# Reworked semaphore ordering: GLA score masking on VectorE, standalone waits before some instructions, and feed-forward PSUM and buffer hand-offs

A Trainium2 kernel in raw Bass, reviewed for correctness before it was run.

## The reference

~~~python
import jax, jax.numpy as jnp
from jax import lax
import numpy as np
D_MODEL = 1024
BATCH = 1
SEQ = 2048
DEPTH = 1
MEM_LEN = 256
GLA_HEADS = 4
GLA_DK = D_MODEL // 16
GLA_DV = D_MODEL // 8
GLA_KW = GLA_HEADS * GLA_DK
GLA_WIDTH = GLA_HEADS * GLA_DV
GLA_GATE_RANK = 16
GLA_TAU = 16.0
GLA_CHUNK = 64
CONV_CH = D_MODEL // 4
CONV_WIDTH = 3
XA_HEADS = 4
XA_DH = D_MODEL // 16
XA_WIDTH = XA_HEADS * XA_DH
MIX_WIDTH = GLA_WIDTH + CONV_CH + XA_WIDTH
IN_SIZES = (GLA_KW, GLA_KW, GLA_WIDTH, GLA_WIDTH, GLA_GATE_RANK,
            CONV_CH, CONV_CH, CONV_CH, XA_WIDTH)
IN_COLS = sum(IN_SIZES)
D_FF = 4 * D_MODEL
LN_EPS = 1e-5
RMS_EPS = 1e-6
kernel_name = "hybrid_gla_shortconv_memxattn_deepnorm"
def layer_norm(x, g, b):
    xf = x.astype(jnp.float32)
    mu = jnp.mean(xf, axis=-1, keepdims=True)
    var = jnp.mean(jnp.square(xf - mu), axis=-1, keepdims=True)
    y = (xf - mu) * lax.rsqrt(var + LN_EPS)
    return (y * g.astype(jnp.float32) + b.astype(jnp.float32)).astype(x.dtype)
def rms_norm(x, g):
    xf = x.astype(jnp.float32)
    y = xf * lax.rsqrt(jnp.mean(jnp.square(xf), axis=-1, keepdims=True) + RMS_EPS)
    return y * g.astype(jnp.float32)
def gla_chunked(q, k, v, log_a):
    B, S, H, dk = q.shape
    dv = v.shape[-1]
    C = GLA_CHUNK
    N = S // C
    def to_chunks(t):
        return t.astype(jnp.float32).reshape(B, N, C, H, t.shape[-1]).transpose(1, 0, 3, 2, 4)
    qc, kc, vc, ac = to_chunks(q), to_chunks(k), to_chunks(v), to_chunks(log_a)
    causal = jnp.tril(jnp.ones((C, C), dtype=bool))
    def step(state, inp):
        q_, k_, v_, a_ = inp
        b = jnp.cumsum(a_, axis=2)
        o_inter = jnp.einsum('bhck,bhkv->bhcv', q_ * jnp.exp(b), state)
        diff = b[:, :, :, None, :] - b[:, :, None, :, :]
        decay = jnp.exp(jnp.where(causal[:, :, None], diff, -jnp.inf))
        scores = jnp.einsum('bhik,bhjk,bhijk->bhij', q_, k_, decay)
        o_intra = jnp.einsum('bhij,bhjv->bhiv', scores, v_)
        b_last = b[:, :, -1:, :]
        k_dec = k_ * jnp.exp(b_last - b)
        state = (jnp.exp(b_last[:, :, 0, :])[..., None] * state
                 + jnp.einsum('bhck,bhcv->bhkv', k_dec, v_))
        return state, o_inter + o_intra
    s0 = jnp.zeros((B, H, dk, dv), jnp.float32)
    _, o = lax.scan(step, s0, (qc, kc, vc, ac))
    return o.transpose(1, 0, 3, 2, 4).reshape(B, S, H, dv)
def causal_short_conv(u, w):
    width = w.shape[0]
    S = u.shape[1]
    up = jnp.pad(u, ((0, 0), (width - 1, 0), (0, 0)))
    return sum(up[:, i:i + S, :] * w[i] for i in range(width))
def memory_cross_attention(q, mk, mv):
    s = jnp.einsum('bshd,bmhd->bhsm', q, mk).astype(jnp.float32) * (q.shape[-1] ** -0.5)
    p = jax.nn.softmax(s, axis=-1).astype(mv.dtype)
    return jnp.einsum('bhsm,bmhd->bshd', p, mv)
def hybrid_mixer(h, mem, w_in, w_gate_up, b_gate, conv_w, gla_norm_g, w_mem_kv, w_out):
    B, S, _ = h.shape
    z = h @ w_in
    offsets = [int(o) for o in np.cumsum(IN_SIZES)[:-1]]
    q, k, v, g, a_low, c_b, c_c, c_h, xq = jnp.split(z, offsets, axis=-1)
    q = q.reshape(B, S, GLA_HEADS, GLA_DK) * (GLA_DK ** -0.5)
    k = k.reshape(B, S, GLA_HEADS, GLA_DK)
    v = v.reshape(B, S, GLA_HEADS, GLA_DV)
    log_a = jax.nn.log_sigmoid((a_low @ w_gate_up + b_gate).astype(jnp.float32)) / GLA_TAU
    log_a = log_a.reshape(B, S, GLA_HEADS, GLA_DK)
    o = gla_chunked(q, k, v, log_a)
    o = rms_norm(o, gla_norm_g).astype(h.dtype)
    y_gla = (o * jax.nn.silu(g.reshape(B, S, GLA_HEADS, GLA_DV))).reshape(B, S, GLA_WIDTH)
    y_conv = c_b * causal_short_conv(c_c * c_h, conv_w)
    M = mem.shape[1]
    mk, mv = jnp.split(mem @ w_mem_kv, 2, axis=-1)
    y_xa = memory_cross_attention(xq.reshape(B, S, XA_HEADS, XA_DH),
                                  mk.reshape(B, M, XA_HEADS, XA_DH),
                                  mv.reshape(B, M, XA_HEADS, XA_DH)).reshape(B, S, XA_WIDTH)
    return jnp.concatenate([y_gla, y_conv, y_xa], axis=-1) @ w_out
def setup_inputs(seed: int = 0) -> dict:
    key = jax.random.key(seed)
    ks = jax.random.split(key, 20)
    f32 = jnp.float32
    beta = (8.0 * DEPTH) ** -0.25
    def nrm(k, shape, scale):
        return jax.random.normal(k, shape, f32) * scale
    L = DEPTH
    return {
        "x": jax.random.normal(ks[0], (BATCH, SEQ, D_MODEL), f32),
        "mem": jax.random.normal(ks[1], (BATCH, MEM_LEN, D_MODEL), f32),
        "w_in": nrm(ks[2], (L, D_MODEL, IN_COLS), D_MODEL ** -0.5),
        "w_gate_up": nrm(ks[3], (L, GLA_GATE_RANK, GLA_KW), GLA_GATE_RANK ** -0.5),
        "b_gate": nrm(ks[4], (L, GLA_KW), 0.1),
        "conv_w": nrm(ks[5], (L, CONV_WIDTH, CONV_CH), CONV_WIDTH ** -0.5),
        "gla_norm_g": 1.0 + nrm(ks[6], (L, GLA_DV), 0.02),
        "w_mem_kv": nrm(ks[7], (L, D_MODEL, 2 * XA_WIDTH), D_MODEL ** -0.5),
        "w_out": nrm(ks[8], (L, MIX_WIDTH, D_MODEL), beta * MIX_WIDTH ** -0.5),
        "ln1_g": 1.0 + nrm(ks[9], (L, D_MODEL), 0.02),
        "ln1_b": nrm(ks[10], (L, D_MODEL), 0.02),
        "w_ff1": nrm(ks[11], (L, D_MODEL, D_FF), D_MODEL ** -0.5),
        "w_ff2": nrm(ks[12], (L, D_FF, D_MODEL), beta * D_FF ** -0.5),
        "ln2_g": 1.0 + nrm(ks[13], (L, D_MODEL), 0.02),
        "ln2_b": nrm(ks[14], (L, D_MODEL), 0.02),
    }
def reference(x, mem, w_in, w_gate_up, b_gate, conv_w, gla_norm_g, w_mem_kv, w_out,
              ln1_g, ln1_b, w_ff1, w_ff2, ln2_g, ln2_b):
    alpha = (2.0 * DEPTH) ** 0.25
    for l in range(DEPTH):
        mix = hybrid_mixer(x, mem, w_in[l], w_gate_up[l], b_gate[l], conv_w[l],
                           gla_norm_g[l], w_mem_kv[l], w_out[l])
        x = layer_norm(alpha * x + mix, ln1_g[l], ln1_b[l])
        ff = jnp.square(jax.nn.relu(x @ w_ff1[l])) @ w_ff2[l]
        x = layer_norm(alpha * x + ff, ln2_g[l], ln2_b[l])
    return x
_drawn_inputs = setup_inputs
def setup_inputs(seed=0):
    import zlib
    import numpy as np
    out = dict(_drawn_inputs(seed))
    spreads = {}
    factors = {'b_gate': 6.1,
     'gla_norm_g': 22.899,
     'ln1_g': 2.734,
     'ln1_b': 2.766,
     'ln2_g': 7.522,
     'ln2_b': 7.883,
     'mem': 3.957,
     'w_mem_kv': 3.886}
    for name, (base, spread) in spreads.items():
        noise = np.random.default_rng([zlib.crc32(name.encode()), seed]).standard_normal(out[name].shape)
        drawn = base * np.exp(spread * noise) if base else spread * noise
        out[name] = __import__('jax').numpy.asarray(drawn.astype(out[name].dtype))
    for name, factor in factors.items():
        out[name] = (out[name] * factor).astype(out[name].dtype)
    return out
~~~

## The kernel before

This version failed with a data race:

~~~text
RaceCondition: Single-core race (core 0)
WRITE(probs) without proper synchronization with prior op WRITE(probs) which is DVE instruction #71, but this WRITE is only synchronized with DVE instructions through #70.
Prior Instruction I-4208 : DVE TensorCopy wait:S[dve_step]>=10 out=[dt.float32@probs_set+64:[[256, 64], [1, 64]]] in=[dt.float32@sc0_set+384:[[512, 64], [1, 64]]] 
Current Instruction I-4209 : DVE CopyPredicated out=[dt.float32@probs_set+1:[[256, 128], [2, 64]]] in=[dt.uint8@masks_set:[[384, 128], [1, 64]], dt.float32@sc0_set:[[512, 128], [1, 64]]] 
~~~

Parts that the change does not touch are left out, as marked.

~~~python
from contextlib import ExitStack
import concourse.bass as bass
from concourse import mybir
F32 = mybir.dt.float32
F32R = mybir.dt.float32r
U8 = mybir.dt.uint8
ALU = mybir.AluOpType
ACT = mybir.ActivationFunctionType
AX_X = mybir.AxisListType.X
P = 128
BLK = 512
CH = 128
NCH = BLK // CH
LEVELS = [1, 2, 4, 8, 16, 32, 64]
DK, DV, HEADS = 64, 128, 4
RANK = 16
LN_EPS, RMS_EPS = 1e-5, 1e-6
ALPHA = 2.0 ** 0.25
TAU = 16.0
RAW = 2
RING = 4
J_OUT, J_Q, J_V, J_XQ = 0, 8, 12, 16
J_C0, J_H0, J_G0, J_G1, J_B0, J_C1, J_H1, J_B1, J_G2, J_G3 = range(18, 28)
GATE_TILE = [J_G0, J_G1, J_G2, J_G3]
SC_USES, OB_USES, AUX_USES = 20, 12, 23
ACT_STEPS_FIRST, ACT_STEPS = 4, 8
DVE_STEPS_FIRST, DVE_STEPS = 58, 66
K_ORDER = [0, 2, 3, 1]
def three_products(pe):
    def three(dst, a_hi, a_lo, b_hi, b_lo, first, last):
        pe.matmul(dst, a_hi, b_lo, start=first, stop=False)
        pe.matmul(dst, a_lo, b_hi, start=False, stop=False)
        return pe.matmul(dst, a_hi, b_hi, start=False, stop=last)
    return three
def hybrid_layer(nc, x, mem, w_in, w_gate_up, b_gate, conv_w, gla_norm_g, w_mem_kv, w_out,
                 ln1_g, ln1_b, w_ff1, w_ff2, ln2_g, ln2_b, normed, out):
    S, D = x.shape[1], x.shape[2]
    KT = D // P
    NBLK = S // BLK
    DFF = w_ff1.shape[2]
    M = mem.shape[1]
    HALF = S // 2
    NT = HALF // P
    NFB = DFF // (2 * P)
# ... lines 45 to 52 left out
    COL_Q, COL_V, COL_G = 0, 512, 1024
    COL_LOW = 1536
    COL_B, COL_C, COL_H, COL_XQ = 1552, 1808, 2064, 2320
    SLOT_COL = {J_Q: 0, J_Q + 1: 128, J_Q + 2: 256, J_Q + 3: 384, J_XQ: COL_XQ, J_XQ + 1: COL_XQ + 128,
# ... lines 57 to 65 left out
    with ExitStack() as ctx:
        def sb(name, shape, dt=F32):
            return ctx.enter_context(nc.sbuf_tensor(name, shape, dt))
        def sem(name):
            return ctx.enter_context(nc.semaphore(name))
# ... lines 71 to 124 left out
        main = [ctx.enter_context(nc.psum_tensor(f"main{i}", [P, 512], F32)) for i in range(RING)]
        sc = [ctx.enter_context(nc.psum_tensor(f"sc{i}", [P, 512], F32)) for i in range(2)]
        ob = ctx.enter_context(nc.psum_tensor("ob", [P, 512], F32))
        aux = ctx.enter_context(nc.psum_tensor("aux", [P, 512], F32))
# ... lines 129 to 158 left out
        class Steps:
            def __init__(self, eng, semaphore, base):
                self.eng, self.semaphore, self.base, self.count = eng, semaphore, base, 0
            def mark(self, ins):
                ins.then_inc(self.semaphore, 1)
                self.count += 1
            def settle(self):
                self.eng.wait_ge(self.semaphore, self.base + self.count)
        @block.sync
        def _(sp):
            def load(t, j, source):
                if not (isinstance(t, int) and slot_n(t, j) < RAW):
                    sp.wait_ge(lo_done, slot_n(t, j) - RAW + 1)
                shape = source.shape
                dst = raw[:, j % RAW, :].rearrange("p (k n) -> p k n", k=shape[1])
                sp.dma_start(dst, source).then_inc(raw_landed[j % RAW], 16)
            for i in range(4):
                src = wkv_v[:, :, P * i:P * i + P] if i < 2 else wkv_v[:, 4 * (i - 2):4 * (i - 2) + 4, 256:512]
                load(0, 4 + i, src)
            for j in range(J_Q, 28):
# ... lines 179 to 185 left out
        def _(pool):
# ... lines 187 to 202 left out
            pool.affine_select(out=ident[:, :], in_=ident[:, :], compare_op=ALU.not_equal, fill=1.0, base=0,
                               pattern=[[-1, P]], channel_multiplier=1).then_inc(const_done, 1)
            for l, s in enumerate(LEVELS[:6]):
                m = mask_f[:, l, :].rearrange("p (n w) -> p n w", w=s)
                pool.affine_select(out=m, in_=m, compare_op=ALU.is_ge, fill=0.0, base=0,
                                   pattern=[[-2 * s, 64 // s], [0, s]], channel_multiplier=1).then_inc(const_step, 1)
            pool.wait_ge(const_step, 9)
            for l, s in enumerate(LEVELS[:6]):
                m = mask_f[:, l, :].rearrange("p (n w) -> p n w", w=s)
                pool.affine_select(out=m, in_=m, compare_op=ALU.is_ge, fill=0.0, base=s - 1,
                                   pattern=[[2 * s, 64 // s], [0, s]], channel_multiplier=-1).then_inc(const_step, 1)
            pool.wait_ge(const_step, 15)
            pool.tensor_copy(masks[:, :, :], mask_f).then_inc(const_done, 1)
            pool.memset(mean_w[:, :], 1.0 / DV).then_inc(const_done, 1)
            pool.memset(k_lev[:, :, :], 0.0).then_inc(const_done, 1)
            pool.memset(state[:, :, :, :], 0.0).then_inc(const_done, 1)
            pool.memset(u[:, :, :], 0.0).then_inc(const_done, 1)
            pool.memset(eps_rms[:, :], RMS_EPS).then_inc(const_done, 1)
            pool.memset(eps_ln[:, :], LN_EPS).then_inc(const_done, 1)
            def load_x(t, j):
                pool.dma_start(rows[:, j, :], x_rows[bass.ds(BLK * t + P * j, P), :]).then_inc(x_landed[j], 16)
            def load_residual(t, j):
                pool.wait_ge(sc_done[0], SC_USES * t + 2 + j + 1)
                pool.wait_ge(sc_done[1], SC_USES * t + 2 + j + 1)
                pool.dma_start(rows[:, j, :], x_rows[bass.ds(BLK * (t - 1) + P * j, P), :]).then_inc(
                    res_landed[j], 16)
            def store_normed(t, j):
                pool.wait_ge(ln_out, 4 * (t - 1) + j + 1)
                pool.dma_start(normed[bass.ds(BLK * (t - 1) + P * j, P), :], rows[:, j, :]).then_inc(stored[j], 16)
            pool.wait_ge(sc_done[0], 2)
            pool.wait_ge(sc_done[1], 2)
            for j in range(4):
                load_x(0, j)
            with pool.Fori(1, NBLK) as t:
                for j in range(4):
                    pool.wait_ge(sc_done[0], SC_USES * (t - 1) + 2 + j + 1)
                    pool.wait_ge(sc_done[1], SC_USES * (t - 1) + 2 + j + 1)
                    pool.wait_ge(stored[j], 16 * (t - 1))
                    load_x(t, j)
                for j in range(4):
                    load_residual(t, j)
                for j in range(4):
                    store_normed(t, j)
            for j in range(4):
# ... lines 247 to 254 left out
        def _(pe):
            three = three_products(pe)
            def transposes(u_sc, j):
                for b in range(2):
                    pe.wait_ge(sc_free[b], u_sc)
                    for k in range(4):
                        src = rows[:, j, P * (4 * b + k):P * (4 * b + k) + P]
                        ins = pe.transpose(sc[b][:, P * k:P * k + P], src, ident[:, :])
                    ins.then_inc(sc_done[b], 1)
            def column_quarter(t, j, q):
# ... lines 265 to 300 left out
            def score(t, hp, c):
# ... lines 302 to 306 left out
                for e in range(2):
                    pe.wait_ge(sc_free[e], SC_USES * t + 2 + (4 if hp == 0 else 16) + c)
                    r = slice(64 * e, 64 * e + 64)
                    for l in range(7):
# ... lines 311 to 321 left out
            def attend(t, hp, c):
                tok = slice(CH * c, CH * c + CH)
                for e in range(2):
                    pe.wait_ge(sc_free[e], SC_USES * t + 2 + (4 if hp == 0 else 16) + c + 1)
                pe.wait_ge(ob_free, OB_USES * t + (0 if hp == 0 else 8) + c)
                aux_turn(t, 3 + 10 * hp + 2 * c + 1)
                if hp == 0:
# ... lines 329 to 339 left out
            def mean_square(t, hp):
                for e in range(2):
                    aux_turn(t, 3 + 10 * hp + 8 + e)
                    pe.wait_ge(sq_ready, 4 * t + 2 * hp + e + 1)
                    pe.matmul(aux[:, :], mean_w[:, :], rr[:, e, :], start=True, stop=True).then_inc(aux_done, 1)
            def xattn_score(t, j):
                if j == 0:
                    for i in range(2):
                        pe.wait_ge(main_free[i], turn(t, J_XQ) + 1)
                for e in range(2):
                    pe.wait_ge(sc_free[e], SC_USES * t + 2 + 8 + 2 * j)
                    for i in range(2):
                        ins = pe.matmul(sc[e][:, M * i:M * i + M], xqT[64 * e:64 * e + 64, i, P * j:P * j + P],
                                        mkT[64 * e:64 * e + 64, i, :], start=True, stop=True)
                    ins.then_inc(sc_done[e], 1)
            def xattn_transpose(t, j):
                pe.wait_ge(xp_ready, 4 * t + j + 1)
                for m in range(2):
                    pe.wait_ge(sc_free[m], SC_USES * t + 2 + 9 + 2 * j)
                    for h in range(4):
                        ins = pe.transpose(sc[m][:, P * h:P * h + P], xp[:, h, P * m:P * m + P], ident[:, :])
                    ins.then_inc(sc_done[m], 1)
            def xattn_attend(t, j):
                pe.wait_ge(sc_free[0], SC_USES * t + 2 + 10 + 2 * j)
                pe.wait_ge(sc_free[1], SC_USES * t + 2 + 10 + 2 * j)
                pe.wait_ge(ob_free, OB_USES * t + 4 + j)
                for h in range(4):
# ... lines 367 to 370 left out
            def mixer_block(t, with_out):
# ... lines 372 to 374 left out
                if with_out:
                    output_projection(t)
                pe.wait_ge(sc_free[0], SC_USES * t + 2 + 4)
                pe.wait_ge(sc_free[1], SC_USES * t + 2 + 4)
                aux_turn(t, 0)
                for k in range(KT):
# ... lines 381 to 417 left out
            transposes(1, 1)
            pe.wait_ge(sc_free[0], 2)
            pe.wait_ge(sc_free[1], 2)
            for i in range(2):
                pe.wait_ge(lo_done, i + 1)
# ... lines 423 to 455 left out
        def _(act):
# ... lines 457 to 467 left out
            def xT_part(n, uses, b, j):
                act.wait_ge(sc_done[b], uses + 1)
                act.activation(xT_hi[:, 4 * b:4 * b + 4, P * j:P * j + P],
                               sc[b][:, :].rearrange("p (k n) -> p k n", k=4), ACT.Copy).then_inc(xt_hi_done, 1)
            def gate_in(t, i):
                if i < 2 and isinstance(t, int) and t == 0:
# ... lines 474 to 495 left out
            def copy_o(t, hp, c):
                act.wait_ge(ob_done, OB_USES * t + (0 if hp == 0 else 8) + c + 1)
                if c == 0:
                    act.wait_ge(yraw_ready, 6 * t + 2 * hp)
                act.activation(oT[:, :, CH * c:CH * c + CH], ob[:, 0:2 * CH].rearrange("p (e n) -> p e n", e=2),
                               ACT.Copy).then_inc(ob_free, 1)
            def square(t, hp):
                act.wait_ge(on_ready, 4 * t + 2 * hp)
                act.wait_ge(ob_free, OB_USES * t + (0 if hp == 0 else 8) + 4)
                for e in range(2):
                    act.activation(rr[:, e, :], oT[:, e, :], ACT.Square).then_inc(sq_ready, 1)
# ... lines 507 to 512 left out
            def mixer_block(t, with_out, steps):
# ... lines 514 to 521 left out
                for i in range(4):
                    tile_done(t, J_Q + i)
                    dst = qT if i < 2 else kT
                    act.activation(dst[:, i % 2, :], main[(J_Q + i) % 4][:, :], ACT.Copy,
                                   scale=(DK ** -0.5 if i < 2 else 1.0)).then_inc(main_free[(J_Q + i) % 4], 1)
                    next_split(t, J_Q + i)
                    if i in (0, 2):
# ... lines 529 to 562 left out
                for j in range(4):
                    act.wait_ge(xmax_ready, 4 * t + j + 1)
                    for e in range(2):
                        act.wait_ge(sc_done[e], SC_USES * t + 2 + 8 + 2 * j + 1)
                        for i in range(2):
                            ins = act.activation(xp[:, 2 * i + e, :], sc[e][:, M * i:M * i + M], ACT.Exp,
                                                 bias=xnmax[:, 2 * e + i:2 * e + i + 1],
                                                 accum_out=xsum[:, 2 * i + e:2 * i + e + 1])
                        ins.then_inc(sc_free[e], 1)
                    if j == 0:
                        inverse_rms(t, 0, steps)
                    act.wait_ge(sc_done[0], SC_USES * t + 2 + 9 + 2 * j + 1)
                    act.activation(xpT[:, 0, :], sc[0][:, :], ACT.Copy).then_inc(sc_free[0], 1)
                    if j == 1:
                        exp_gate(t, 0, J_G0)
# ... lines 578 to 653 left out
        def _(dve):
# ... lines 655 to 665 left out
            def xT_part(n, b, j):
                dve.wait_ge(xt_hi_done, n + 1)
                dst = (slice(None), slice(4 * b, 4 * b + 4), slice(P * j, P * j + P))
                dve.tensor_tensor(xT_lo[dst], sc[b][:, :].rearrange("p (k n) -> p k n", k=4), xT_hi[dst].bitcast(F32),
                                  ALU.subtract).then_inc(sc_free[b], 1)
            def log_gates(t, steps):
                for hp in range(2):
                    dve.wait_ge(soft_ready, 2 * t + hp + 1)
                    steps.mark(dve.scalar_tensor_tensor(out=gate[:, hp, :], in0=gate[:, hp, :], scalar=0.0,
                                                        in1=rr[:, hp, :], op0=ALU.min, op1=ALU.subtract))
                for i in range(4):
                    dve.wait_ge(main_free[(J_Q + i) % 4], turn(t, J_Q + i) + 1)
            def cumulate(t, hp, steps):
                if hp == 1:
                    dve.wait_ge(ob_done, OB_USES * t + 4)
                steps.settle()
                for c in range(NCH):
                    steps.mark(dve.tensor_tensor_scan(q_dec[:, CH * c:CH * c + CH], ones[:, :],
                                                      gate[:, hp, CH * c:CH * c + CH], 0.0, ALU.mult, ALU.add))
                steps.settle()
                steps.mark(dve.tensor_copy(b_last[:, :], q_dec[:, CH - 1:BLK:CH]))
                steps.mark(dve.tensor_tensor(gate[:, hp, :], qT[:, hp, :], kT[:, hp, :], ALU.mult))
                steps.settle()
            def exponents_q(t, hp):
                for l, s in enumerate(LEVELS):
                    b = level_view(q_dec[:, :], s)
                    ref = b[:, :, s - 1:s].to_broadcast([P, BLK // (2 * s), s])
                    dve.tensor_tensor(q_lev[:, l, :].rearrange("p (n w) -> p n w", w=s), b[:, :, s:2 * s], ref,
                                      ALU.subtract)
            def k_side(l):
                s = LEVELS[l]
                return k_top[:, :, :] if l == 6 else level_view(k_lev[:, l - 1, :], s)[:, :, 0:s]
            def exponents_k(t, hp):
                for l in range(1, 7):
                    s = LEVELS[l]
                    b = level_view(q_dec[:, :], s)
                    ref = b[:, :, s - 1:s].to_broadcast([P, BLK // (2 * s), s])
# ... lines 703 to 705 left out
                                  q_dec[:, :].rearrange("p (c w) -> p c w", w=CH), ALU.subtract
                                  ).then_inc(expo_ready, 1)
            def decayed(t, hp):
                dve.wait_ge(exp_ready, 2 * t + hp + 1)
                for l, s in enumerate(LEVELS):
                    dst = q_lev[:, l, :].rearrange("p (n w) -> p n w", w=s)
                    dve.tensor_tensor(dst, dst, level_view(qT[:, hp, :], s)[:, :, s:2 * s], ALU.mult)
                    if l > 0:
                        dve.tensor_tensor(k_side(l), k_side(l), level_view(kT[:, hp, :], s)[:, :, 0:s], ALU.mult)
                dve.tensor_tensor(q_dec[:, :], q_dec[:, :], qT[:, hp, :], ALU.mult)
                dve.tensor_tensor(k_dec[:, :], k_dec[:, :], kT[:, hp, :], ALU.mult).then_inc(prep_ready, 1)
            def mask_scores(t, hp, c, steps):
                for e in range(2):
                    dve.wait_ge(sc_done[e], SC_USES * t + 2 + (4 if hp == 0 else 16) + c + 1)
                    steps.mark(dve.tensor_scalar(probs[:, e, :], ident[:, :], sc[e][:, 448:449], None, ALU.mult))
                for e in range(2):
                    steps.settle()
                    dve.tensor_copy(probs[0:64, e, 64:128], sc[e][0:64, 384:448])
                    for l, s in enumerate(LEVELS[:6]):
                        ins = dve.copy_predicated(level_view(probs[:, e, :], s)[:, :, s:2 * s],
                                                  masks[:, l, :].rearrange("p (n w) -> p n w", w=s),
                                                  sc[e][:, 64 * l:64 * l + 64].rearrange("p (n w) -> p n w", w=s))
                    ins.then_inc(sc_free[e], 1)
            def update_state(t, hp, c):
                dve.wait_ge(aux_done, AUX_USES * t + 3 + 10 * hp + 2 * c + 2)
                for e in range(2):
                    r = slice(64 * e, 64 * e + 64)
                    ins = dve.scalar_tensor_tensor(out=state[r, hp, e, :], in0=state[r, hp, e, :],
                                                   scalar=decay_last[r, c:c + 1], in1=aux[r, DV * e:DV * e + DV],
                                                   op0=ALU.mult, op1=ALU.add)
                ins.then_inc(aux_free, 1)
            def normalise_o(t, hp):
                for e in range(2):
                    dve.wait_ge(rms_ready, 4 * t + 2 * hp + e + 1)
                    dve.scalar_tensor_tensor(out=oT[:, e, :], in0=oT[:, e, :], scalar=rms_g[:, 0:1], in1=rr[:, e, :],
                                             op0=ALU.mult, op1=ALU.mult).then_inc(on_ready, 1)
            def silu(t, g, j, steps):
                use = (1, 2, 4, 5)[g]
                buf = gin[:, use % 2, :]
                dve.wait_ge(gin_ready, 4 * t + g + 1)
                steps.mark(dve.tensor_scalar(buf, buf, 1.0, None, ALU.add))
                steps.settle()
                steps.mark(dve.reciprocal(buf, buf))
                steps.settle()
                dve.tensor_tensor(buf, buf, main[j % 4][:, :], ALU.mult).then_inc(main_free[j % 4], 1)
            def gated(t, g, j):
# ... lines 752 to 760 left out
            def conv_input(t, ch, j, steps):
                steps.mark(dve.tensor_copy(u[:, ch, 0:2], u[:, ch, BLK:BLK + 2]))
                steps.settle()
                tile_done(t, j)
                c_tile = J_C0 if ch == 0 else J_C1
                dve.wait_ge(main_free[c_tile % 4], turn(t, c_tile) + 1)
                dve.tensor_tensor(u[:, ch, 2:BLK + 2], gin[:, ch, :], main[j % 4][:, :], ALU.mult
                                  ).then_inc(main_free[j % 4], 1)
            def conv(t, ch, j, steps):
                acc = y_raw[:, ch, :]
                h_tile = J_H0 if ch == 0 else J_H1
                dve.wait_ge(main_free[h_tile % 4], turn(t, h_tile) + 1)
                steps.mark(dve.tensor_scalar(acc, u[:, ch, 0:BLK], taps[:, ch, 0:1], None, ALU.mult))
                for w in (1, 2):
                    steps.settle()
                    steps.mark(dve.scalar_tensor_tensor(out=acc, in0=u[:, ch, w:w + BLK], scalar=taps[:, ch, w:w + 1],
                                                        in1=acc, op0=ALU.mult, op1=ALU.add))
                steps.settle()
                tile_done(t, j)
                dve.tensor_tensor(acc, acc, main[j % 4][:, :], ALU.mult).then_inc(yraw_ready, 1)
                dve.wait_ge(yraw_ready, 6 * t + 3 + ch)
                dve.tensor_copy(xmax[:, 0:1], main[j % 4][:, 0:1]).then_inc(main_free[j % 4], 1)
            def output_part(t, steps):
                for half in range(2):
                    for c in range(4):
                        if not (isinstance(t, int) and t == NBLK and half == 1):
                            next_split(t, 4 * half + c)
                    for c in range(4):
                        tile_done(t, 4 * half + c)
                        if half == 0:
                            dve.wait_ge(res_landed[c], 16 * t)
                        dst = rows[:, c, 512 * half:512 * half + 512]
                        dve.scalar_tensor_tensor(out=dst, in0=dst, scalar=ALPHA, in1=main[c][:, :],
                                                 op0=ALU.mult, op1=ALU.add).then_inc(main_free[c], 1)
                        if half == 1:
                            dve.wait_ge(main_free[c], turn(t, 4) + 1)
                            for i in range(2):
                                steps.mark(dve.bn_stats(stats[:, c, i, :], rows[:, c, 512 * i:512 * i + 512]))
                            steps.settle()
                            dve.bn_aggr(mvar[:, c, :], stats[:, c, :, :]).then_inc(ln_stats, 1)
                for c in range(4):
                    dve.wait_ge(ln_rstd, 4 * (t - 1) + c + 1)
                    dve.tensor_scalar(rows[:, c, :], rows[:, c, :], mvar[:, c, 0:1], rstd[:, c:c + 1],
                                      ALU.subtract, ALU.mult).then_inc(ln_out, 1)
            def softmax_max(t, j, steps):
                for e in range(2):
                    dve.wait_ge(sc_done[e], SC_USES * t + 2 + 8 + 2 * j + 1)
                    steps.mark(dve.tensor_reduce(xmax[:, 2 * e:2 * e + 2],
                                                 sc[e][:, :].rearrange("p (i m) -> p i m", i=2), AX_X, ALU.max))
                steps.settle()
                dve.tensor_scalar(xnmax[:, :], xmax[:, :], -1.0, None, ALU.mult).then_inc(xmax_ready, 1)
            def softmax_norm(t, j, steps):
                for e in range(2):
                    dve.wait_ge(sc_free[e], SC_USES * t + 2 + 8 + 2 * j + 1)
                steps.mark(dve.reciprocal(xrec[:, :], xsum[:, :]))
                steps.settle()
                for h in range(4):
                    ins = dve.tensor_scalar(xp[:, h, :], xp[:, h, :], xrec[:, h:h + 1], None, ALU.mult)
                ins.then_inc(xp_ready, 1)
            def mixer_block(t, with_out, steps):
# ... lines 821 to 845 left out
                for j in range(4):
# ... lines 847 to 855 left out
                    dve.wait_ge(sc_done[1], SC_USES * t + 2 + 9 + 2 * j + 1)
                    dve.tensor_copy(xpT[:, 1, :], sc[1][:, :]).then_inc(sc_free[1], 1)
                    if j in (1, 3):
                        g = j // 2
# ... lines 860 to 918 left out
def feed_forward(nc, normed, ln1_g, ln1_b, w1_v, w2_rows, ln2_g, ln2_b, out_rows, KT, HALF, NT, NFB):
    D = KT * P
    with ExitStack() as ctx:
        def sb(name, shape, dt=F32):
            return ctx.enter_context(nc.sbuf_tensor(name, shape, dt))
        def sem(name):
            return ctx.enter_context(nc.semaphore(name))
# ... lines 926 to 946 left out
        fm = [ctx.enter_context(nc.psum_tensor(f"fm{i}", [P, 512], F32)) for i in range(4)]
        fo = [ctx.enter_context(nc.psum_tensor(f"fo{i}", [P, 512], F32)) for i in range(4)]
# ... lines 949 to 965 left out
        def slot_n(hf, fb, s):
            return 4 * NFB * hf + 4 * fb + s
        def fm_turn(hf, fb):
            return (4 + NFB) * hf + 4 + fb
        def fm_n(hf, fb, i):
            return 4 * fm_turn(hf, fb) + i
        def fo_n(hf, fb, i):
            return 16 * NFB * hf + 16 * fb + i
        def h_n(hf, fb, i):
            return 4 * NFB * hf + 4 * fb + i
        @block.sync
        def _(sp):
            def load(hf, fb, first=False):
                for s in range(4):
# ... lines 980 to 987 left out
                    sp.dma_start(dst, src).then_inc(raw_landed[s], 16)
            load(0, 0, True)
            with sp.Fori(1, NFB) as fb:
                load(0, fb)
            with sp.Fori(0, NFB) as fb:
                load(1, fb)
        @block.gpsimd
        def _(pool):
# ... lines 996 to 1010 left out
            for hf in range(2):
# ... lines 1012 to 1015 left out
                for c in range(NT):
                    pool.wait_ge(fm_done, fm_n(hf, -4, 8 * (c // 4) + 8))
                    pool.wait_ge(init_step, 2 + NT * hf + c)
                    pool.tensor_tensor(acc[:, c, :], acc[:, c, :], g1_row[:, :], ALU.mult).then_inc(init_step, 1)
# ... lines 1020 to 1023 left out
                    pool.tensor_tensor(acc[:, c, :], acc[:, c, :], g2_row[:, :], ALU.mult).then_inc(scale_step, 1)
                    pool.wait_ge(scale_step, NT * hf + c + 1)
                    pool.tensor_tensor(acc[:, c, :], acc[:, c, :], b2_row[:, :], ALU.add).then_inc(out_ready, 1)
                    pool.wait_ge(out_ready, NT * hf + c + 1)
                    pool.dma_start(out_rows[HALF * hf + P * c:HALF * hf + P * c + P, :], acc[:, c, :]
                                   ).then_inc(out_stored[c], 16)
            for c in range(NT):
                pool.wait_ge(out_stored[c], 32)
        @block.tensor
        def _(pe):
            three = three_products(pe)
            def hidden(hf, fb):
                for i in range(4):
                    f, sb_ = i // 2, i % 2
                    pe.wait_ge(lo_done, slot_n(hf, fb, f) + 1)
                    pe.wait_ge(fm_free[i], fm_turn(hf, fb))
                    tok = slice(512 * sb_, 512 * sb_ + 512)
                    for k in range(KT):
                        col = slice(P * k, P * k + P)
                        ins = three(fm[i][:, :], w_hi[:, f, col], w_lo[:, f, col], xT_hi[:, k, tok], xT_lo[:, k, tok],
                                    k == 0, k == KT - 1)
                    ins.then_inc(fm_done, 1)
            def project(hf, fb):
                pe.wait_ge(lo_done, slot_n(hf, fb, 3) + 1)
                for i in range(16):
                    c, d = i // 2, i % 2
                    if i % 8 == 0:
                        pe.wait_ge(h_lo_ready, h_n(hf, fb, 2 + i // 8) + 1)
                    pe.wait_ge(fo_free[i % 4], 4 * NFB * hf + 4 * fb + i // 4)
                    tok = slice(P * c, P * c + P)
                    for f in range(2):
                        ins = three(fo[i % 4][:, :], h_hi[:, f, tok], h_lo[:, f, tok],
                                    w_hi[:, 2 + f, 512 * d:512 * d + 512], w_lo[:, 2 + f, 512 * d:512 * d + 512],
                                    f == 0, f == 1)
                    ins.then_inc(fo_done, 1)
            pe.wait_ge(const_done, 1)
            for hf in range(2):
                for i in range(16):
                    sb_, k = i // 8, i % 8
                    pe.wait_ge(fm_free[i % 4], fm_turn(hf, -4) + i // 4)
                    for c in range(4):
                        if k == 0:
                            pe.wait_ge(n_landed[4 * sb_ + c], 16 * (hf + 1))
                        ins = pe.transpose(fm[i % 4][:, P * c:P * c + P], acc[:, 4 * sb_ + c, P * k:P * k + P],
                                           ident[:, :])
                    ins.then_inc(fm_done, 1)
                pe.wait_ge(x_lo_ready, 16 * (hf + 1))
                with pe.Fori(0, NFB) as fb:
                    hidden(hf, fb)
                    project(hf, fb)
        @block.scalar
        def _(act):
            def split(hf, fb, s):
                act.wait_ge(raw_landed[s], 16 * (NFB * hf + fb + 1))
                if s < 2:
                    act.wait_ge(fm_done, fm_n(hf, fb - 1, 2 * s + 2))
                elif not (isinstance(fb, int) and hf == 0 and fb == 0):
                    act.wait_ge(fo_done, fo_n(hf, fb, 0))
                act.activation(w_hi[:, s, :], raw[:, s, :], ACT.Copy).then_inc(hi_done, 1)
            def hidden(hf, fb):
                for i in range(5):
                    if i < 4:
                        act.wait_ge(fm_done, fm_n(hf, fb, i) + 1)
                        act.wait_ge(hraw_ready, h_n(hf, fb, i) - 1)
                        act.activation(relu[:, i % 2, :], fm[i][:, :], ACT.Relu).then_inc(relu_ready, 1)
                    if i > 0:
                        f, sb_ = (i - 1) // 2, (i - 1) % 2
                        act.wait_ge(hraw_ready, h_n(hf, fb, i - 1) + 1)
                        act.activation(h_hi[:, f, 512 * sb_:512 * sb_ + 512], h_raw[:, (i - 1) % 2, :], ACT.Copy
                                       ).then_inc(h_hi_ready, 1)
            act.wait_ge(col_landed, 32)
            act.wait_ge(const_done, 2)
            for hf in range(2):
                for i in range(16):
                    sb_, k = i // 8, i % 8
                    act.wait_ge(fm_done, fm_n(hf, -4, i) + 1)
                    if i >= 2:
                        act.wait_ge(x_lo_ready, 16 * hf + i - 1)
                    elif hf == 1:
                        act.wait_ge(hraw_ready, h_n(1, 0, 0))
                    act.activation(relu[:, i % 2, :], fm[i % 4][:, :], ACT.Identity, scale=g1_col[:, k:k + 1],
                                   bias=b1_col[:, k:k + 1]).then_inc(fm_free[i % 4], 1)
                    act.wait_ge(fm_free[i % 4], fm_turn(hf, -4) + i // 4 + 1)
                    act.activation(xT_hi[:, k, 512 * sb_:512 * sb_ + 512], relu[:, i % 2, :], ACT.Copy
                                   ).then_inc(x_hi_ready, 1)
                if hf == 0:
                    split(0, 0, 0)
                    split(0, 0, 1)
                with act.Fori(0, NFB - 1) as fb:
                    split(hf, fb, 2)
                    split(hf, fb, 3)
                    hidden(hf, fb)
                    split(hf, fb + 1, 0)
                    split(hf, fb + 1, 1)
                split(hf, NFB - 1, 2)
                split(hf, NFB - 1, 3)
                hidden(hf, NFB - 1)
                if hf == 0:
                    split(1, 0, 0)
                    split(1, 0, 1)
                for c in range(NT):
                    act.wait_ge(ln_stats, NT * hf + c + 1)
                    act.activation(rstd[:, c:c + 1], mvar[:, c, 1:2], ACT.Ln, bias=eps_ln[:, :]).then_inc(ln_step, 1)
                    act.wait_ge(ln_step, NT * hf + c + 1)
                    act.activation(rstd[:, c:c + 1], rstd[:, c:c + 1], ACT.Exp, scale=-0.5).then_inc(ln_rstd, 1)
        @block.vector
        def _(dve):
            def split(hf, fb, s):
                dve.wait_ge(hi_done, slot_n(hf, fb, s) + 1)
                dve.tensor_tensor(w_lo[:, s, :], raw[:, s, :], w_hi[:, s, :].bitcast(F32), ALU.subtract
                                  ).then_inc(lo_done, 1)
            def hidden(hf, fb):
                for i in range(5):
                    if i < 4:
                        dve.wait_ge(relu_ready, h_n(hf, fb, i) + 1)
                        dve.scalar_tensor_tensor(out=h_raw[:, i % 2, :], in0=fm[i][:, :], scalar=0.0,
                                                 in1=relu[:, i % 2, :], op0=ALU.max, op1=ALU.mult
                                                 ).then_inc(hraw_ready, 1)
                    if i > 0:
                        f, sb_ = (i - 1) // 2, (i - 1) % 2
                        tok = slice(512 * sb_, 512 * sb_ + 512)
                        dve.wait_ge(h_hi_ready, h_n(hf, fb, i - 1) + 1)
                        dve.tensor_tensor(h_lo[:, f, tok], h_raw[:, (i - 1) % 2, :], h_hi[:, f, tok].bitcast(F32),
                                          ALU.subtract).then_inc(h_lo_ready, 1)
            def add(hf, fb, i):
                c, d = i // 2, i % 2
                dve.wait_ge(fo_done, fo_n(hf, fb, i) + 1)
                dst = acc[:, c, 512 * d:512 * d + 512]
                dve.tensor_tensor(dst, dst, fo[i % 4][:, :], ALU.add).then_inc(fo_free[i % 4], 1)
            def normalise(hf, c):
                dve.wait_ge(ln_rstd, NT * hf + c + 1)
                dve.tensor_scalar(acc[:, c, :], acc[:, c, :], mvar[:, c, 0:1], rstd[:, c:c + 1],
                                  ALU.subtract, ALU.mult).then_inc(ln_out, 1)
            for hf in range(2):
# ... lines 1158 to 1163 left out
                if hf == 0:
                    split(0, 0, 0)
                    split(0, 0, 1)
                with dve.Fori(0, NFB - 1) as fb:
                    split(hf, fb, 2)
                    split(hf, fb, 3)
# ... lines 1170 to 1173 left out
                    for i in range(16):
                        add(hf, fb, i)
                split(hf, NFB - 1, 2)
                split(hf, NFB - 1, 3)
                hidden(hf, NFB - 1)
                if hf == 0:
                    split(1, 0, 0)
                    split(1, 0, 1)
                for c in range(NT):
                    add(hf, NFB - 1, 2 * c)
                    add(hf, NFB - 1, 2 * c + 1)
                    for d in range(2):
                        i = 2 * c + d
                        dve.wait_ge(fo_free[i % 4], 4 * NFB * (hf + 1) - 4 + i // 4 + 1)
                        dve.bn_stats(stats[:, c, d, :], acc[:, c, 512 * d:512 * d + 512]).then_inc(stats_step, 1)
                    dve.wait_ge(stats_step, 2 * NT * hf + 2 * c + 2)
# ... lines 1190 to 1193 left out
_INS = ["x", "mem", "w_in", "w_gate_up", "b_gate", "conv_w", "gla_norm_g", "w_mem_kv", "w_out",
        "ln1_g", "ln1_b", "w_ff1", "w_ff2", "ln2_g", "ln2_b"]
def kernel(**inputs):
# ... lines 1197 to 1202 left out
    for name in _INS:
        a = _np.ascontiguousarray(inputs[name])
        arrays[f"in_{name}_dram"] = a
        args.append(nc.dram_tensor(f"in_{name}_dram", a.shape, _mybir.dt.from_np(a.dtype), kind="ExternalInput").ap())
    B, S, D = inputs["x"].shape
    args.append(nc.dram_tensor("normed_dram", (S, D), _mybir.dt.float32, kind="Internal").ap())
    args.append(nc.dram_tensor("out_0_dram", (B, S, D), _mybir.dt.float32, kind="ExternalOutput").ap())
# ... lines 1210 to 1213 left out
~~~

## The change

The masked assembly of the attention scores in `probs` is ordered step by step on VectorE. The diagonal comes first, then the 64-wide corner, then six predicated levels, with both heads handled at each level and the step counter raised to match. Waits in front of the Pool DMAs, the predicated copies and one `bn_aggr` are put on separate no-ops. In the feed-forward part, the reuse of the `fm` banks, the early weight splits of the second half and the `h_raw` double buffer each get a wait that counts exactly the events protecting them.

~~~diff
--- before.py
+++ after.py
@@ -23,9 +23,9 @@
 J_C0, J_H0, J_G0, J_G1, J_B0, J_C1, J_H1, J_B1, J_G2, J_G3 = range(18, 28)
 GATE_TILE = [J_G0, J_G1, J_G2, J_G3]
 SC_USES, OB_USES, AUX_USES = 20, 12, 23
 ACT_STEPS_FIRST, ACT_STEPS = 4, 8
-DVE_STEPS_FIRST, DVE_STEPS = 58, 66
+DVE_STEPS_FIRST, DVE_STEPS = 154, 162
 K_ORDER = [0, 2, 3, 1]
 def three_products(pe):
     def three(dst, a_hi, a_lo, b_hi, b_lo, first, last):
         pe.matmul(dst, a_hi, b_lo, start=first, stop=False)
@@ -219,16 +219,19 @@
             pool.memset(u[:, :, :], 0.0).then_inc(const_done, 1)
             pool.memset(eps_rms[:, :], RMS_EPS).then_inc(const_done, 1)
             pool.memset(eps_ln[:, :], LN_EPS).then_inc(const_done, 1)
             def load_x(t, j):
+                pool.nop(nofuse=True)
                 pool.dma_start(rows[:, j, :], x_rows[bass.ds(BLK * t + P * j, P), :]).then_inc(x_landed[j], 16)
             def load_residual(t, j):
                 pool.wait_ge(sc_done[0], SC_USES * t + 2 + j + 1)
                 pool.wait_ge(sc_done[1], SC_USES * t + 2 + j + 1)
+                pool.nop(nofuse=True)
                 pool.dma_start(rows[:, j, :], x_rows[bass.ds(BLK * (t - 1) + P * j, P), :]).then_inc(
                     res_landed[j], 16)
             def store_normed(t, j):
                 pool.wait_ge(ln_out, 4 * (t - 1) + j + 1)
+                pool.nop(nofuse=True)
                 pool.dma_start(normed[bass.ds(BLK * (t - 1) + P * j, P), :], rows[:, j, :]).then_inc(stored[j], 16)
             pool.wait_ge(sc_done[0], 2)
             pool.wait_ge(sc_done[1], 2)
             for j in range(4):
@@ -717,16 +720,22 @@
             def mask_scores(t, hp, c, steps):
                 for e in range(2):
                     dve.wait_ge(sc_done[e], SC_USES * t + 2 + (4 if hp == 0 else 16) + c + 1)
                     steps.mark(dve.tensor_scalar(probs[:, e, :], ident[:, :], sc[e][:, 448:449], None, ALU.mult))
-                for e in range(2):
+                steps.settle()
+                for e in range(2):
+                    steps.mark(dve.tensor_copy(probs[0:64, e, 64:128], sc[e][0:64, 384:448]))
+                for l, s in enumerate(LEVELS[:6]):
                     steps.settle()
-                    dve.tensor_copy(probs[0:64, e, 64:128], sc[e][0:64, 384:448])
-                    for l, s in enumerate(LEVELS[:6]):
+                    dve.nop(nofuse=True)
+                    for e in range(2):
                         ins = dve.copy_predicated(level_view(probs[:, e, :], s)[:, :, s:2 * s],
                                                   masks[:, l, :].rearrange("p (n w) -> p n w", w=s),
                                                   sc[e][:, 64 * l:64 * l + 64].rearrange("p (n w) -> p n w", w=s))
-                    ins.then_inc(sc_free[e], 1)
+                        if l == 5:
+                            ins.then_inc(sc_free[e], 1)
+                        else:
+                            steps.mark(ins)
             def update_state(t, hp, c):
                 dve.wait_ge(aux_done, AUX_USES * t + 3 + 10 * hp + 2 * c + 2)
                 for e in range(2):
                     r = slice(64 * e, 64 * e + 64)
@@ -796,8 +805,9 @@
                             dve.wait_ge(main_free[c], turn(t, 4) + 1)
                             for i in range(2):
                                 steps.mark(dve.bn_stats(stats[:, c, i, :], rows[:, c, 512 * i:512 * i + 512]))
                             steps.settle()
+                            dve.nop(nofuse=True)
                             dve.bn_aggr(mvar[:, c, :], stats[:, c, :, :]).then_inc(ln_stats, 1)
                 for c in range(4):
                     dve.wait_ge(ln_rstd, 4 * (t - 1) + c + 1)
                     dve.tensor_scalar(rows[:, c, :], rows[:, c, :], mvar[:, c, 0:1], rstd[:, c:c + 1],
@@ -1035,9 +1045,9 @@
             def hidden(hf, fb):
                 for i in range(4):
                     f, sb_ = i // 2, i % 2
                     pe.wait_ge(lo_done, slot_n(hf, fb, f) + 1)
-                    pe.wait_ge(fm_free[i], fm_turn(hf, fb))
+                    pe.wait_ge(hraw_ready, h_n(hf, fb, 0))
                     tok = slice(512 * sb_, 512 * sb_ + 512)
                     for k in range(KT):
                         col = slice(P * k, P * k + P)
                         ins = three(fm[i][:, :], w_hi[:, f, col], w_lo[:, f, col], xT_hi[:, k, tok], xT_lo[:, k, tok],
@@ -1059,9 +1069,11 @@
             pe.wait_ge(const_done, 1)
             for hf in range(2):
                 for i in range(16):
                     sb_, k = i // 8, i % 8
-                    pe.wait_ge(fm_free[i % 4], fm_turn(hf, -4) + i // 4)
+                    pe.wait_ge(fm_free[i % 4], 4 * hf + i // 4)
+                    if hf == 1:
+                        pe.wait_ge(hraw_ready, h_n(1, 0, 0))
                     for c in range(4):
                         if k == 0:
                             pe.wait_ge(n_landed[4 * sb_ + c], 16 * (hf + 1))
                         ins = pe.transpose(fm[i % 4][:, P * c:P * c + P], acc[:, 4 * sb_ + c, P * k:P * k + P],
@@ -1074,18 +1086,20 @@
         @block.scalar
         def _(act):
             def split(hf, fb, s):
                 act.wait_ge(raw_landed[s], 16 * (NFB * hf + fb + 1))
-                if s < 2:
+                if isinstance(fb, int) and fb == 0 and s < 2:
+                    if hf == 1:
+                        act.wait_ge(fm_done, fm_n(0, NFB - 1, 2 * s + 2))
+                elif s < 2:
                     act.wait_ge(fm_done, fm_n(hf, fb - 1, 2 * s + 2))
                 elif not (isinstance(fb, int) and hf == 0 and fb == 0):
                     act.wait_ge(fo_done, fo_n(hf, fb, 0))
                 act.activation(w_hi[:, s, :], raw[:, s, :], ACT.Copy).then_inc(hi_done, 1)
             def hidden(hf, fb):
                 for i in range(5):
                     if i < 4:
                         act.wait_ge(fm_done, fm_n(hf, fb, i) + 1)
-                        act.wait_ge(hraw_ready, h_n(hf, fb, i) - 1)
                         act.activation(relu[:, i % 2, :], fm[i][:, :], ACT.Relu).then_inc(relu_ready, 1)
                     if i > 0:
                         f, sb_ = (i - 1) // 2, (i - 1) % 2
                         act.wait_ge(hraw_ready, h_n(hf, fb, i - 1) + 1)
@@ -1102,9 +1116,9 @@
                     elif hf == 1:
                         act.wait_ge(hraw_ready, h_n(1, 0, 0))
                     act.activation(relu[:, i % 2, :], fm[i % 4][:, :], ACT.Identity, scale=g1_col[:, k:k + 1],
                                    bias=b1_col[:, k:k + 1]).then_inc(fm_free[i % 4], 1)
-                    act.wait_ge(fm_free[i % 4], fm_turn(hf, -4) + i // 4 + 1)
+                    act.wait_ge(fm_free[i % 4], 4 * hf + i // 4 + 1)
                     act.activation(xT_hi[:, k, 512 * sb_:512 * sb_ + 512], relu[:, i % 2, :], ACT.Copy
                                    ).then_inc(x_hi_ready, 1)
                 if hf == 0:
                     split(0, 0, 0)
@@ -1135,8 +1149,9 @@
             def hidden(hf, fb):
                 for i in range(5):
                     if i < 4:
                         dve.wait_ge(relu_ready, h_n(hf, fb, i) + 1)
+                        dve.wait_ge(h_lo_ready, h_n(hf, fb, 0 if i < 2 else i - 1))
                         dve.scalar_tensor_tensor(out=h_raw[:, i % 2, :], in0=fm[i][:, :], scalar=0.0,
                                                  in1=relu[:, i % 2, :], op0=ALU.max, op1=ALU.mult
                                                  ).then_inc(hraw_ready, 1)
                     if i > 0:
~~~

## The check

The check is the build for the chip, then a run in the instruction-level simulator with its race detector on. The run must end, and the outputs must be finite and agree with the reference within bounds. The ways it can end:

A. it passes
B. a data race: two accesses to the same memory (SBUF, PSUM or DRAM) that nothing orders, a PSUM bank conflict among them
C. a semaphore race: a wait that different increments can meet, or an increment or clear that is not ordered with a wait and can change what the wait sees
D. deadlock or hang: instructions wait on each other for ever, whether the build finds the cycle, the simulator stops, or the run times out
E. NaN or inf turns up in an output or on the way
F. wrong values: finite, but they differ from the reference by more than the check allows
G. a read of memory that was never written or still holds another tile's data, or an access out of bounds
H. the build refuses the kernel: no space, an operand or instruction that the hardware rules do not allow, or a check of the builder such as low-precision accumulation
I. the chip stops the program with an error

## The review, before the run

**Score masking.** The reported race was `tensor_copy` into `probs[0:64, e, 64:128]` followed by an unordered predicated copy. The Trainium skill ("VectorE: DVE Perf Modes") says back-to-back VectorE instructions are not a visibility fence, so each overlap needs a semaphore.
- `steps.settle()` now stands between the diagonal and the corner copies, and before each of the six levels. Levels overlap in columns (level 0 writes 1, 3, 5…; level 1 writes 2, 3, 6, 7…), and each is settled.
- Level 5 increments `sc_free[e]` instead of the step counter. The next writer of `probs[:, e, :]` waits for `sc_done[e]` of chunk c+1. `score` issues that only after `sc_free[e]` reaches the base plus c+1, so the chain closes per head.
- `attend` waits on both `sc_free` semaphores before it reads `probs`.
- PE may refill `sc[0]` while VectorE reads `sc[1]`; these are different banks.

**Step counts.** The old first block was 2 (log gates) + 12 (cumulate) + 16 (mask) + 8 (silu) + 2 + 6 (conv) + 8 + 4 (softmax) = 58. A mask call now marks 2 + 2 + 10 = 14 instead of 2. Eight calls add 96, giving 154. `output_part` adds eight `bn_stats` marks, giving 162. Both constants match.

**`fm` banks.** `fm_free` is incremented in visible code only by ScalarE's transposed-tile reads, four per bank per half.
- The new waits `4 * hf + i // 4` and `+ 1` fit that. The old 20-per-half counts could not be reached.
- `hidden` on PE waits for `hraw_ready >= h_n(hf, fb, 0)`. That covers the previous trip's VectorE reads, and the ScalarE reads through `relu_ready`.
- At hf=0, fb=0 this value is 0, but `pe.wait_ge(x_lo_ready, 16 * (hf + 1))` already protects the transposes.
- For hf=1 the transposes wait for 64, which is all hidden reads of the first half.

**Early split for half 1.** The wait is now `fm_n(0, NFB - 1, 2 * s + 2)`, that is 78 and 80. `fm_done` reaches 16 + 64 = 80 without half 1. The old values 94 and 96 needed transposes that themselves waited on ScalarE's later layer norm, which was a cycle.

**`relu`.** The deleted ScalarE wait is covered. At iteration i−1 ScalarE waits for `hraw_ready` of i−2, and iteration 4 covers the next trip's first two writes. On the first trip `fm_done` carries PE's wait on `x_lo_ready`.

**`h_raw`.** For i=2 and i=3 VectorE waits for `h_lo_ready` at base+1 and base+2. Those subtractions were issued in iterations 1 and 2, so no self-deadlock. For i<2 it waits for the whole previous trip. `h_lo` follows `h_hi_ready`, so ScalarE's read is covered.

**Other feed-forward hazards.**
- `h_hi` and `h_lo` rewrites follow `fm_done` of the next `hidden`, which PE issues after `project`.
- `w_hi[2:4]` waits for `fo_done`.
- Repeated adds into `acc` are ordered through `fo_free` and `fo_done`.
- The first add also needs Pool's initialisation of `acc`. That wait must be in omitted lines.

**No-ops.** They follow the waits on the same engine and only hold back later issue, so they remove no ordering.

**Mixer after the first mask.**
- `update_state` orders successive chunks through `aux_free` and `aux_done`.
- The dummy write to `xmax` in `conv` precedes later marked and settled instructions.
- Reuse of `xp`, `xsum`, `xrec` and `xpT` follows the `sc` chain.
- `rows` passes through `x_landed`, `sc_done`, `res_landed`, `ln_out` and `stored`.

**Shapes and numerics.** Level exponents are non-positive. The corner copy reads only partitions 0–63, matching `k_top`. Operand shapes are unchanged.

**Least trust.** The earlier run stopped at the first mask, so the rest of the mixer, its loop and the whole feed-forward part have not been exercised. The order of `mask_scores(c+1)` against PE's read of `probs` in `attend(c)` rests on omitted lines. `update_state(c)`, waiting on `aux_done`, would close it if it runs between them.

Chances: A 61%, B 16%, C 4%, D 6%, E 1%, F 5%, G 2%, H 4%, I 1%.

Forecast: A

## The result

The version passed the check.

## Why

The shown failure names one overlap. A VectorE `tensor_copy` wrote `probs` at 64-127, and the `CopyPredicated` behind it was synchronised only through instruction #70, not #71. In the old code nothing stood between that copy and the six predicated copies.

**Masking order.** The new code settles after the two diagonals, marks both corner copies, and settles again before each level. Levels overlap in memory: with `[:, :, s:2 * s]`, s=1 writes columns 1, 3, 5, 7 and s=2 writes 2, 3, 6, 7. So one settle after the corner copy would still have left level 0 against level 1 unordered. The two heads write different `e` planes and need no order within a level.

**Level 5.** It increments `sc_free[e]`, not the step counter. The next writer of the same plane waits for `sc_done[e]`, which PE raises only after `pe.wait_ge(sc_free[e], ...)`. `attend` also waits for `+ c + 1` on both heads before the scores are used.

**Step constants.** A mask call marks 2 + 2 + 5 x 2 = 14 steps instead of 2. Eight calls add 96, so 58 becomes 154 and 66 becomes 162. If 58 and 66 had been left, these constants would no longer match the steps that the code marks. Not run.

**`fm` counts.** In the visible code `fm_free` rises four times per bank in each half, at the Identity activation. The new waits, `4 * hf + i // 4` on PE and that plus one on ScalarE, follow this count. The old `pe.wait_ge(fm_free[i], fm_turn(hf, fb))` asked for 5 at fb=1, and the visible code stops at 4 in the first half. That would be a stall, but the old run ended earlier, so it is not run. The replacement, `h_n(hf, fb, 0)` on `hraw_ready`, is reachable and follows both readers of the banks, because VectorE's read waits for `relu_ready`.

**Second-half splits.** They now wait for 78 and 80 on `fm_done`. The first half makes 16 + 64 = 80 increments, so both values are reached without the second half. The old 94 and 96 needed second-half transposes while ScalarE still stood before its layer-norm work.

**`h_raw`.** The added wait is base+1 at i=2 and base+2 at i=3. The subtractions for indices 0 and 1 are issued in iterations 1 and 2, so both values can arrive. With `i` in place of `i - 1`, VectorE at i=2 would wait for a subtraction that stands later in its own order, and would hang. Not run.

**`relu`.** As an ordering of the `relu` accesses, the dropped wait was redundant. At iteration i-1 ScalarE already waits for the VectorE read of index i-2, and iteration 4 covers the first two writes of the next trip.

**Not settled.** The evidence does not show what each no-op was needed for, or whether any could go. Nor do the runs show which feed-forward edits were necessary; the new wait in PE's `hidden` may be redundant, since `project` already waits for `h_lo_ready`, which follows all four `fm` reads of its trip. The order between `mask_scores(c+1)` and PE's use of `probs` for chunk c lies partly in omitted lines; the pass shows only that the detector found no race there.

## On a chip

No run on a chip is shown. The Trainium skill page "ScalarE: Activation LUTs" describes activations as piecewise cubics and measures `exp` off by up to 165 ULP, so how the gates, softmax and `Ln`/`Exp` normalisation agree on silicon remains to be measured.

## The review in hindsight

The forecast was right. The deciding steps were the counts: "A mask call now marks 2 + 2 + 10 = 14 instead of 2. Eight calls add 96, giving 154", together with the reachable totals for `fm_free` and `fm_done`. They tied the changed step constants and the `fm_free` and `fm_done` waits to a number of increments that the code can produce.

One step was stated more firmly than the lines allow. "The old values 94 and 96 needed transposes that themselves waited on ScalarE's later layer norm, which was a cycle" needs the Pool reload of `acc` for the second half, which lies in omitted lines. The visible part of that link is PE's `n_landed` wait for 32 and ScalarE's split standing before its layer-norm loop, so the layer-norm link should have been marked as an inference. The cycle itself follows by another route from the visible increments: 94 and 96 need second-half transposes past the first four, and these wait for `fm_free` increments that ScalarE makes in its second-half loop, after these splits.

The review also took the new wait in PE's `hidden` as the protection of the `fm` banks without noting that `project` already waits for `h_lo_ready`, which implies the same reads. That did not affect the forecast.

The doubt about `probs` between chunks was fair and was named as resting on omitted lines.

## What to carry to other kernels

When several VectorE instructions write overlapping slices of a tile, list the columns of each and put a completion wait between every overlapping pair; the first race reported need not be the only one. When marks are added to a counted step semaphore, recompute every constant that serves as its base. For each wait, add up the increments, from every engine, that can occur without the waiter going on: a target above that total is a hang, and a target that can be met before the protected access has finished does not order that access.
